# A change to a kernel

A Trainium2 kernel in raw Bass for eight cores. Each change is traced through the code before it is run; then its result is given, and at the end why.

## The inputs

From the reference program:

~~~python
D_MODEL = 1024
BATCH = 1
SEQ = 1024
DEPTH = 2
N_MIXERS = 3
ROPE_THETA = 500000.0
EPS = 1e-6
BLOCK = 128
A_HEADS = 16
A_KV_HEADS = 4
A_HEAD_DIM = D_MODEL // A_HEADS
A_ROT_DIM = A_HEAD_DIM // 4
A_WINDOW = 128
B_CONV_WIDTH = 3
C_HEADS = 16
C_NOPE_DIM = 64
C_ROPE_DIM = 32
C_V_DIM = 64
C_Q_RANK = 384
C_KV_RANK = 256
D_FF = ((8 * D_MODEL + 767) // 768) * 256
N_LAYERS_A = (DEPTH + N_MIXERS - 1) // N_MIXERS
N_LAYERS_B = (DEPTH + N_MIXERS - 2) // N_MIXERS
N_LAYERS_C = DEPTH // N_MIXERS
kernel_name = 'hybrid_swa_sink_shortconv_mla_swiglu'
_drawn_inputs = setup_inputs
def setup_inputs(seed: int = 0) -> dict:
    key = jax.random.key(seed)
    ks = jax.random.split(key, 24)
    d = D_MODEL
    out_scale = (2 * DEPTH) ** -0.5
    qkv_width = (A_HEADS + 2 * A_KV_HEADS) * A_HEAD_DIM
    dqk = C_NOPE_DIM + C_ROPE_DIM
    return {
        'x': _normal(ks[0], (BATCH, SEQ, d), 1.0),
        'positions': jax.random.randint(ks[1], (BATCH, 1), 0, 4096, dtype=jnp.int32) + jnp.arange(SEQ, dtype=jnp.int32)[None, :],
        'mix_norm': 1.0 + _normal(ks[2], (DEPTH, d), 0.02),
        'ffn_norm': 1.0 + _normal(ks[3], (DEPTH, d), 0.02),
        'a_w_qkv': _normal(ks[4], (N_LAYERS_A, d, qkv_width), d ** -0.5),
        'a_q_norm': 1.0 + _normal(ks[5], (N_LAYERS_A, A_HEAD_DIM), 0.02),
        'a_k_norm': 1.0 + _normal(ks[6], (N_LAYERS_A, A_HEAD_DIM), 0.02),
        'a_sinks': _normal(ks[7], (N_LAYERS_A, A_HEADS), 0.5),
        'a_w_o': _normal(ks[8], (N_LAYERS_A, A_HEADS * A_HEAD_DIM, d), (A_HEADS * A_HEAD_DIM) ** -0.5 * out_scale),
        'b_w_in': _normal(ks[9], (N_LAYERS_B, d, 3 * d), d ** -0.5),
        'b_conv_w': _normal(ks[10], (N_LAYERS_B, B_CONV_WIDTH, d), B_CONV_WIDTH ** -0.5),
        'b_w_out': _normal(ks[11], (N_LAYERS_B, d, d), d ** -0.5 * out_scale),
        'c_w_down': _normal(ks[12], (N_LAYERS_C, d, C_Q_RANK + C_KV_RANK + C_ROPE_DIM), d ** -0.5),
        'c_q_a_norm': 1.0 + _normal(ks[13], (N_LAYERS_C, C_Q_RANK), 0.02),
        'c_kv_a_norm': 1.0 + _normal(ks[14], (N_LAYERS_C, C_KV_RANK), 0.02),
        'c_w_q_up': _normal(ks[15], (N_LAYERS_C, C_Q_RANK, C_HEADS * dqk), C_Q_RANK ** -0.5),
        'c_w_kv_up': _normal(ks[16], (N_LAYERS_C, C_KV_RANK, C_HEADS * (C_NOPE_DIM + C_V_DIM)), C_KV_RANK ** -0.5),
        'c_q_norm': 1.0 + _normal(ks[17], (N_LAYERS_C, dqk), 0.02),
        'c_k_norm': 1.0 + _normal(ks[18], (N_LAYERS_C, dqk), 0.02),
        'c_w_o': _normal(ks[19], (N_LAYERS_C, C_HEADS * C_V_DIM, d), (C_HEADS * C_V_DIM) ** -0.5 * out_scale),
        'f_w_gate_up': _normal(ks[20], (DEPTH, d, 2 * D_FF), d ** -0.5),
        'f_w_down': _normal(ks[21], (DEPTH, D_FF, d), D_FF ** -0.5 * out_scale),
    }
def setup_inputs(seed=0):
    import zlib
    import numpy as np
    out = dict(_drawn_inputs(seed))
    spreads = {}
    factors = {'mix_norm': 3.528, 'ffn_norm': 4.784, 'a_q_norm': 8.0, 'a_k_norm': 8.0, 'a_sinks': 29.915}
    for name, (base, spread) in spreads.items():
        noise = np.random.default_rng([zlib.crc32(name.encode()), seed]).standard_normal(out[name].shape)
        drawn = base * np.exp(spread * noise) if base else spread * noise
        out[name] = jnp.asarray(drawn.astype(out[name].dtype))
    for name, factor in factors.items():
        out[name] = (out[name] * factor).astype(out[name].dtype)
    return out
~~~

## The kernel

This version passes the check below. Parts that the changes do not touch are left out, as marked.

~~~python
import concourse.bass as bass
import numpy as np
from concourse import mybir
F32 = mybir.dt.float32
F32R = mybir.dt.float32r
I32 = mybir.dt.int32
ALU = mybir.AluOpType
ACT = mybir.ActivationFunctionType
N_CORES = 8
P = 128
D = 1024
S = 1024
KT = D // P
OWN = S // N_CORES
CW = 3
HALO = CW - 1
EPS = 1e-6
FF = ((8 * D + 767) // 768) * 256
FF_TILES = FF // P
# ... lines 20 to 25 left out
FULL = OWN + HALO
CTX = FULL + WINDOW
T_CTX, T_FULL, T_OWN = slice(0, CTX), slice(CTX - FULL, CTX), slice(CTX - OWN, CTX)
QB = FULL // 2
# ... lines 30 to 33 left out
PIECE = 2048
# ... lines 35 to 40 left out
DN0 = GU0 + FF_TILES
CU = DN0 + FF_TILES // 2
BB = CU + KT
OUT = BB + KT // 2
GU1 = OUT + KT // 2
DN1 = GU1 + FF_TILES
N_PIECES = DN1 + FF_TILES // 2
PER_PIECE = PIECE // P
SLOTS = 13
RING = 4
AHEAD = RING
E_CU, E_BB = FF_TILES, FF_TILES + KT
MUL_FFN1, MUL_CONV = FF_TILES + KT // 2, FF_TILES
FF_PAIRS = FF_TILES // 2
# ... lines 55 to 59 left out
G_COLS = G_INV + 1
C_ID, C_PERM, C_ONE, C_HALF, C_MASK = 0, P, 2 * P, 2 * P + 1, 2 * P + 4
C_COLS = C_MASK + 2 * KB
HALF_X, HALF_W = PER_HALF * CTX, PER_HALF * 2 * P
# ... lines 64 to 69 left out
PASSES = ((0, 0), (0, 1), (1, 0))
class Sums:
    def __init__(self, first, kt, stage, before, banks):
        self.first, self.kt, self.stage, self.before, self.banks = first, kt, stage, before, banks
        self.pieces = KT * kt // PER_PIECE
    def at_piece_end(self, m):
        return self.kt * (m + 1) % PER_PIECE == 0
    def ended(self, m):
        if self.at_piece_end(m):
            return True, self.first + self.kt * (m + 1) // PER_PIECE
        return False, self.before + sum(not self.at_piece_end(i) for i in range(m + 1))
# ... lines 81 to 87 stand in the diff
        e = 2.0 ** (np.floor(np.log2(abs(x))) - bits + 1)
        out.append(np.round(x / e) * e)
        x -= out[-1]
    return out
TWO_PI = parts_of(2 * np.pi, 8, 4)
def head_of(i, t, half):
    return (2 * (i // 2) + half) * GRP + (i % 2) * 2 + t
def decoder_kernel(nc, ctx, t, out):
    base = (nc.sbuf_base + 127) // 128 * 128
    at = [0]
    def sb(name, shape, dt, over=None):
        size = int(np.prod(shape)) * 4
        offset = at[0] if over is None else over
        if over is None:
            at[0] += (size + 31) // 32 * 32
        return nc.alloc_sbuf_tensor_at(name, [P] + shape, dt, offset=int(base + offset))
    RAW = [sb(f"RAW{s}", [PIECE], F32) for s in range(SLOTS)]
    W_LO = [sb(f"W_LO{s}", [PIECE], F32R, over=4 * PIECE * s) for s in range(SLOTS)]
    W_HI = sb("W_HI", [RING, PIECE], F32R)
    first_at = []
    FIRST, XH, WK = [], [], []
    for h in range(2):
        first_at.append(at[0])
        FIRST.append(sb(f"FIRST{h}", [FIRST_COLS[h]], F32))
        WK.append(FIRST[h][:, 0:HALF_W].rearrange("p (k n) -> p k n", n=2 * P))
        XH.append(FIRST[h][:, HALF_W:HALF_W + HALF_X].rearrange("p (k n) -> p k n", n=CTX))
    GT = FIRST[0][:, HALF_W + HALF_X:HALF_W + HALF_X + G_COLS]
    xsq_at = at[0]
    XSQ = sb("XSQ", [KT, CTX], F32)
    PT = sb("PT", [3, 2, 4 * QB], F32, over=xsq_at)
    PAIR_ROW = (2 * CTX * 4 + 31) // 32 * 32
    h_at = at[0]
    H = sb("H", [KT, CTX], F32)
    HR = sb("HR", [2, KT, OWN], F32R, over=h_at)
    o_at = at[0]
    OH = sb("OH", [4, 2, FULL], F32)
    at[0] = o_at + 7424
    ROW = (CTX * 4 + 31) // 32 * 32
    ANG = sb("ANG", [2, CTX], F32, over=o_at)
    POSF, TURNS = sb("POSF", [CTX], F32, over=o_at + 3 * ROW), sb("TURNS", [CTX], F32, over=o_at + 4 * ROW)
    COS, SIN, RSB = sb("COS", [CTX], F32), sb("SIN", [CTX], F32), sb("RSB", [CTX], F32)
    TABLES = sb("TABLES", [C_AT + C_COLS], F32)
    CONST, POSI = TABLES[:, C_AT:C_AT + C_COLS], TABLES[:, 0:CTX].bitcast(I32)
    NEGS = sb("NEGS", [4 * N_UNITS], F32)
    FETCH = sb("FETCH", [1], F32)
    MH, NS = sb("MH", [12], F32), sb("NS", [2, 12], F32)
    NQ, NEGG = sb("NQ", [2], F32), sb("NEGG", [1], F32)
    KNS, QNS = sb("KNS", [2, 12], F32), sb("QNS", [4, 2, 8], F32)
    STAT = sb("STAT", [3, 5, 4], F32)
    attention = at[0]
    K2 = sb("K2", [2, CTX], F32, over=xsq_at + PAIR_ROW)
    KSQ = sb("KSQ", [2, CTX], F32, over=o_at + 5 * ROW)
    KG, K1, KR, VT = (sb(n, [2, CTX], F32) for n in "KG K1 KR VT".split())
    VTOK = sb("VTOK", [4, HKV * HD], F32, over=first_at[0])
    QSQ, Q1 = sb("QSQ", [2, 2, FULL], F32, over=first_at[1]), sb("Q1", [2, FULL], F32, over=first_at[1] + 4 * 4 * FULL)
    QG, Q2 = sb("QG", [2, 2, FULL], F32), sb("Q2", [2, FULL], F32)
    QR = sb("QR", [4, 2, FULL], F32)
    PR = sb("PR", [3, 4, KB], F32)
    at[0] = attention
    a_at = at[0]
    AR = sb("AR", [FF_TILES, 2, OWN], F32R)
    A = sb("A", [FF_TILES, FULL], F32, over=a_at)
# ... lines 150 to 155 stand in the diff
    IDN, PERM = CONST[:, C_ID:C_ID + P], CONST[:, C_PERM:C_PERM + P]
    ONE, HALVES = CONST[:, C_ONE:C_ONE + 1], CONST[:, C_HALF:C_HALF + 2]
    def sem(name):
        return ctx.enter_context(nc.semaphore(name))
    first_in, k_used, zeros_set = [sem(f"first_in{h}") for h in range(2)], sem("k_used"), sem("zeros_set")
    stg = [sem(f"stg{s}") for s in range(SLOTS)]
    s_tables, s_out = sem("s_tables"), sem("s_out")
    w_hi, w_split, w_used = sem("w_hi"), sem("w_split"), sem("w_used")
    mh_set, ang, trig, negs = sem("mh_set"), sem("ang"), sem("trig"), sem("negs")
    n_sq, n_acc, n_ss, n_mean, n_pow, n_bc, n_rs, n_hi, n_lo = (sem("n_" + s) for s in "sq acc ss mean pow bc rs hi lo".split())
    k_g, k_sq, k_ss, k_mean, k_pow, k_bc, k_rot, k_1, k_2, k_t, k_r = (
        sem("k_" + s) for s in "g sq ss mean pow bc rot 1 2 t r".split())
    q_g, q_sq, q_ss, q_mean, q_pow, q_rot, q_1, q_2, q_r = (sem("q_" + s) for s in "g sq ss mean pow rot 1 2 r".split())
    v_ev, v_tr, v_tok = sem("v_ev"), sem("v_tr"), sem("v_tok")
    a_sc, a_ttr, a_nm, a_exp, a_den, a_inv, a_pn, a_pt, a_ptc, a_pv = (
        sem("a_" + s) for s in "sc ttr nm exp den inv pn pt ptc pv".split())
    o_out, o_sum, x_add = sem("o_out"), sem("o_sum"), sem("x_add")
    e_rs = sem("e_rs")
# ... lines 174 to 185 stand in the diff
    NORM_BANK = 4
# ... lines 187 to 192 stand in the diff
        return s.stop - s.start
    def q_off(tile, qt):
        return tile * FULL + qt * QB
    def sync_program(sp):
        for h in range(2):
            sp.dma_start(FIRST[h][:], t[f"first{h}"]).then_inc(first_in[h], 16)
        sp.dma_start(TABLES[:], t["tables"]).then_inc(s_tables, 16)
        for p in range(N_PIECES):
            if p >= SLOTS:
                sp.wait_ge(w_used, p - SLOTS + 1)
            sp.dma_start(RAW[p % SLOTS][:], t["weights"][p]).then_inc(stg[p % SLOTS], 16)
        for h in range(2):
            sp.wait_ge(out_ready, h + 1)
            sp.dma_start(out[:, HALF_D[h]], XT[:, HALF_D[h]]).then_inc(s_out, 16)
        sp.wait_ge(s_out, 32)
    def tensor_program(pe):
        mm = nc.tensor.matmul
        def norm_stats(n):
            tok, nb = NORM_TOKENS[n], NORM_BLOCKS[n]
            w, bank = width(tok) // nb, NORM_BANK if n else START_NORM
            pe.wait_ge(n_acc, SQ_STEPS + (KT - 1) * n)
            for b in range(nb):
                c0 = tok.start + b * w
                i = mm(PS[0:w, bank, 400 + b:401 + b], XSQ[:, 0, c0:c0 + w], ONE, start=True, stop=True)
            if n == 0:
                for qt in range(2):
                    c0 = T_FULL.start + qt * QB
                    i = mm(PS[0:QB, bank, 404 + qt:405 + qt], XSQ[:, 0, c0:c0 + QB], ONE, start=True, stop=True)
            i.then_inc(n_ss, 1)
        def norm_spread(n):
            tok, nb = NORM_TOKENS[n], NORM_BLOCKS[n]
            w, bank = width(tok) // nb, NORM_BANK if n else START_NORM
            pe.wait_ge(n_pow, n + 1)
            for b in range(nb):
                i = mm(PS[:, bank, b * w:(b + 1) * w], NS[0:w, 1, b:b + 1].broadcast_to([w, P]), IDN[0:w, 0:w],
                       start=True, stop=True)
            i.then_inc(n_bc, 1)
        def product(p, bank, col, tok, fresh=None, at=0):
            n = width(tok)
            for k in range(KT):
                if fresh is not None:
                    pe.wait_ge(n_hi, KT * fresh + k + 1)
                c = k * 256 + col
                i = mm(PS[:, bank, at:at + n], RAW[p % SLOTS][:, c:c + P], H[:, k, tok], start=(k == 0), stop=(k == KT - 1))
            return i
        def down_part(sums, m, first, end, operand, n, ready):
            for k in range(first, end):
                q = m * sums.kt + k
                p, c = sums.first + q // PER_PIECE, q % PER_PIECE * P
                if q % PER_PIECE == 0:
                    loaded(p)
                if m == 0 or first or end < sums.kt:
                    pe.wait_ge(*ready(k))
                i = mm(PS[:, sums.banks[m % 3], 0:n], RAW[p % SLOTS][:, c:c + P], operand(k),
                       start=(k == 0), stop=(k == sums.kt - 1))
                if q % PER_PIECE == PER_PIECE - 1:
                    i.then_inc(w_used, 1)
                elif k == sums.kt - 1:
                    i.then_inc(d_done, 1)
        def down(sums, operand, n, ready, first=0):
            for m in range(first, KT):
                if m >= 3:
                    pe.wait_ge(x_add, KT * sums.stage + m - 2)
                down_part(sums, m, 0, sums.kt, operand, n, ready)
# ... lines 257 to 263 stand in the diff
                if k % PER_HALF == 0:
                    pe.wait_ge(first_in[k // PER_HALF], 16)
                for tile in range(2):
                    i = mm(PS[:, tile, 0:CTX], WK[k // PER_HALF][:, k % PER_HALF, tile * P:(tile + 1) * P], H[:, k, T_CTX],
                           start=(k == 0), stop=(k == KT - 1))
            i.then_inc(k_used, 1)
        def keys_rotated():
            pe.wait_ge(s_tables, 16)
            pe.wait_ge(k_g, 1)
            for tile in range(2):
                i = mm(PS[:, PT_BANKS[tile], 0:CTX], PERM, KG[:, tile, :], start=True, stop=True)
            i.then_inc(k_rot, 1)
        def keys_stats():
            pe.wait_ge(k_sq, 1)
            for b in range(3):
                for tile in range(2):
                    c = 4 * b + 2 * tile
                    i = mm(PS[0:KBLK, K_STATS, c:c + 2], KSQ[:, tile, b * KBLK:(b + 1) * KBLK], HALVES, start=True, stop=True)
            i.then_inc(k_ss, 1)
        def keys_spread():
            pe.wait_ge(k_2, 1)
            pe.wait_ge(k_pow, 1)
            for tile in range(2):
                for b in range(3):
                    for half in range(2):
                        c = 4 * b + 2 * tile + half
                        f = KNS[0:KBLK, 1, c:c + 1].broadcast_to([KBLK, HD])
                        i = mm(PS[HD * half:HD * half + HD, PT_BANKS[tile], b * KBLK:(b + 1) * KBLK], f, IDN[0:KBLK, 0:KBLK],
                               start=True, stop=True)
            i.then_inc(k_bc, 1)
        def queries(i, tile):
# ... lines 295 to 301 left out
            m = product(TQ[i], Q_BANKS[i], tile * P, T_FULL, at=tile * FULL)
            if tile:
                m.then_inc(w_used, 1)
# ... lines 305 to 314 left out
        def context_values(tile):
# ... lines 316 to 318 left out
            else:
                pe.wait_ge(n_rs, 1)
# ... lines 321 to 323 left out
            if tile:
                i.then_inc(w_used, 1)
# ... lines 326 to 373 left out
        def attended(i, first, end):
# ... lines 375 to 377 left out
            for m in range(first, end):
# ... lines 379 to 382 left out
                for t in range(2):
                    c, at = t * D + m * P, m % 3 * FULL
                    j = mm(PS[:, OUT_BANKS[b], at:at + FULL], RAW[(TO + i) % SLOTS][:, c:c + P], OH[:, i, t, :],
                           start=(i == 0 and t == 0 and m % 3 == 0), stop=(i == 3 and t == 1 and m in (2, 5, KT - 1)))
                if m == KT - 1:
                    j.then_inc(w_used, 1)
# ... lines 389 to 451 left out
        def gated(p, e, cols, tok, norm=None, between=None):
            loaded(p)
            if e >= E_BB + 3:
                pe.wait_ge(mul_done, MUL_CONV + e - E_BB - 2)
            elif e >= 3:
                pe.wait_ge(e_rs, e - 2)
            product(p, SETS[e % 3], cols[0], tok, norm)
# ... lines 459 to 479 stand in the diff
                pe.wait_ge(n_mean, 4)
            if q >= 2:
                pe.wait_ge(act_lo, q - 1)
# ... lines 483 to 512 stand in the diff
            last = n == FF_TILES // 2 - 1
            for f, h in [(0, 0), (1, 0), (0, 1), (1, 1)]:
                k = 2 * n + f
                pe.wait_ge(act_lo, n + 1)
                for w, a in PASSES:
                    c = f * D + h * (D // 2)
                    i = mm(PS[:, Y_BANK + h, :], AR[:, k, a, :], weight(p, w)[:, c:c + D // 2],
                           start=(k == 0 and (w, a) == PASSES[0]), stop=(k == FF_TILES - 1 and (w, a) == PASSES[-1]))
                if last and (f, h) == (1, 0):
                    i.then_inc(y_half, 1)
            i.then_inc(w_used, 1)
            if n == 0:
                inner_transposed(FF_PAIRS - 1)
    def scalar_program(act):
        def op(dst, src, f=ACT.Copy, **kw):
            return nc.scalar.activation(dst, src, f, **kw)
        def split_hi(p):
# ... lines 530 to 541 stand in the diff
        def down(sums):
            for i in range(sums.pieces):
                for m in sums.tiles_of(i):
                    act.wait_ge(x_add, KT * sums.stage + m + 1)
                    operand_hi(sums.stage + 1, m)
        act.wait_ge(mh_set, 1)
        op(FETCH[:], MH[:, 0:1])
        for h in range(2):
            act.wait_ge(first_in[h], 16)
            for k in range(PER_HALF * h, PER_HALF * (h + 1)):
                operand_hi(0, k)
        def queries_taken(i):
            act.wait_ge(w_used, TQ[i] + 1)
# ... lines 555 to 561 left out
            op(QG[:, i % 2, :, :], q, scale=NEGG[:]).then_inc(q_g, 1)
            op(QSQ[:, i % 2, :, :], q, ACT.Square).then_inc(q_sq, 1)
        act.wait_ge(k_used, 1)
        op(KG[:], PS[:, 0:2, 0:CTX], scale=GT[:, G_K:G_K + 1]).then_inc(k_g, 1)
        op(KSQ[:], PS[:, 0:2, 0:CTX], ACT.Square).then_inc(k_sq, 1)
# ... lines 567 to 576 left out
        def exponentials(u):
            act.wait_ge(a_nm, u + 1)
            for j in range(4):
                op(PR[0:QB, u % 3, j, :], PR[0:QB, u % 3, j, :], ACT.Exp, scale=-1.0, bias=STAT[0:QB, u % 3, 0, j:j + 1],
                   accum_out=STAT[0:QB, u % 3, 2, j:j + 1])
# ... lines 582 to 614 left out
        for m in range(KT):
            act.wait_ge(x_add, m + 1)
            operand_hi(1, m)
        for j in range(FF_TILES):
# ... lines 619 to 621 left out
            if j >= 2:
                act.wait_ge(mul_done, j - 1)
            op(SG[:, j % 2, 0:FULL], SUM[:, j % 2, 0, :], ACT.Silu).then_inc(silu_done, 1)
        down(SUMS_F0)
        def first_tap(j):
            act.wait_ge(z_done, j + 1)
            if j:
                act.wait_ge(y_step, CW * j)
            op(Y[:, j, :], Z[:, j % 2, 0:OWN], scale=GT[:, G_CONV + j:G_CONV + j + 1]).then_inc(y_step, 1)
        for j in range(KT):
            if j:
# ... lines 633 to 644 stand in the diff
        act.wait_ge(n_pow, 4)
        for q in range(FF_PAIRS):
            p = GU1 + 2 * q
# ... lines 648 to 663 stand in the diff
                transposed_hi(FF_PAIRS - 1)
    def vector_program(dve):
        tt, ts, stt = nc.vector.tensor_tensor, nc.vector.tensor_scalar, nc.vector.scalar_tensor_tensor
# ... lines 667 to 674 stand in the diff
            dve.wait_ge(n_ss, n + 1)
            bank = NORM_BANK if n else START_NORM
            i = ts(NS[0:w, 0, 0:nb], PS[0:w, bank, 400:400 + nb], 1.0 / D, EPS, ALU.mult, ALU.add)
            if n == 0:
                i = ts(NQ[0:QB, :], PS[0:QB, bank, 404:406], 1.0 / D, EPS, ALU.mult, ALU.add)
# ... lines 680 to 687 stand in the diff
        r, quarter = ANG[:, 0, :], ANG[:, 1, :]
        reduction = [lambda: nc.vector.tensor_copy(POSF[:], POSI[:]),
                     lambda: ts(r, POSF[:], GT[:, G_INV:G_INV + 1], None, ALU.mult),
                     lambda: ts(TURNS[:], r, 1 / (2 * np.pi), None, ALU.mult),
                     lambda: ts(TURNS[:], TURNS[:], ROUND, None, ALU.add),
                     lambda: ts(TURNS[:], TURNS[:], -ROUND, None, ALU.add)]
        for part in TWO_PI:
            reduction.append(lambda part=part: stt(r, TURNS[:], -float(part), r, ALU.mult, ALU.add))
        reduction += [lambda: ts(r, r, PI_IN, -PI_IN, ALU.min, ALU.max),
                      lambda: stt(quarter, r, -1.0, r, ALU.mult, ALU.max),
                      lambda: ts(quarter, quarter, -1.0, float(np.float32(np.pi / 2)), ALU.mult, ALU.add)]
# ... lines 699 to 707 left out
        while half > 1:
# ... lines 709 to 713 left out
            tt(XSQ[:, 0:half, :], XSQ[:, 0:half, :], XSQ[:, half:2 * half, :], ALU.add).then_inc(n_acc, 1)
        def keys_sine():
            dve.wait_ge(trig, 2)
            dve.wait_ge(k_rot, 1)
            tt(K2[:], PS[:, PT_BANKS[0]:PT_BANKS[1] + 1, 0:CTX], SIN[:].unsqueeze(1).broadcast_to([P, 2, CTX]),
               ALU.mult).then_inc(k_2, 1)
        def keys_mean():
            dve.wait_ge(n_mean, 1)
            dve.wait_ge(k_ss, 1)
            by_block = "p (b c) -> p b c"
            stt(KNS[0:KBLK, 0, :].rearrange(by_block, b=3), NS[0:KBLK, 0, 0:3].unsqueeze(2).broadcast_to([KBLK, 3, 4]), HD * EPS,
                PS[0:KBLK, K_STATS, 0:12].rearrange(by_block, b=3), ALU.mult, ALU.add).then_inc(k_mean, 1)
        def keys_added():
            dve.wait_ge(k_1, 1)
            dve.wait_ge(k_2, 1)
            tt(K1[:], K1[:], K2[:], ALU.add).then_inc(k_t, 1)
        def keys_normed():
            dve.wait_ge(k_t, 1)
            dve.wait_ge(k_bc, 1)
            stt(KR[:], K1[:], float(HD ** 0.5), PS[:, PT_BANKS[0]:PT_BANKS[1] + 1, 0:CTX], ALU.mult, ALU.mult).then_inc(k_r, 1)
        def queries_sine(i):
# ... lines 735 to 737 left out
            tt(Q2[:], PS[:, Q_BANKS[i], 0:2 * FULL].rearrange("p (t n) -> p t n", t=2),
               SIN[:, T_FULL].unsqueeze(1).broadcast_to([P, 2, FULL]), ALU.mult).then_inc(q_2, 1)
        def queries_mean(i):
            by_block = "p (b c) -> p b c"
            stt(QNS[0:QB, i, 0, :].rearrange(by_block, b=2), NQ[0:QB, :].unsqueeze(2).broadcast_to([QB, 2, 4]), HD * EPS,
                PS[0:QB, Q_BANKS[i], 400:408].rearrange(by_block, b=2), ALU.mult, ALU.add).then_inc(q_mean, 1)
        def queries_added(i):
            dve.wait_ge(q_1, i + 1)
            dve.wait_ge(q_2, i + 1)
            tt(QR[:, i, :, :], Q1[:], Q2[:], ALU.add).then_inc(q_r, 1)
# ... lines 748 to 751 left out
        def context_scaled():
            dve.wait_ge(w_used, TV + 1)
            dve.wait_ge(n_rs, 1)
            tt(VT[:], PS[:, 2:4, 0:CTX], RSB[:].unsqueeze(1).broadcast_to([P, 2, CTX]), ALU.mult).then_inc(v_ev, 1)
# ... lines 756 to 761 left out
        def masked(u):
# ... lines 763 to 767 left out
            for j in range(4):
                half, qt = j // 2, j % 2
                f = 4 * qt + 2 * tile + half
                nc.vector.tensor_tensor_reduce(
                    out=PR[0:QB, u % 3, j, :], in0=PS[0:QB, S_BANKS[half], qt * KB:(qt + 1) * KB],
                    in1=CONST[0:QB, C_MASK + qt * KB:C_MASK + (qt + 1) * KB], scale=QNS[0:QB, i, 1, f:f + 1],
                    scalar=NEGS[0:QB, 4 * u + j:4 * u + j + 1], op0=ALU.add, op1=ALU.min,
                    accum_out=STAT[0:QB, u % 3, 0, j:j + 1]).then_inc(a_ttr, 1)
            dve.wait_ge(a_ttr, 4 * (u + 1))
            tt(STAT[0:QB, u % 3, 1, :], STAT[0:QB, u % 3, 0, :], NEGS[0:QB, 4 * u:4 * u + 4], ALU.subtract).then_inc(a_nm, 1)
        def denominators(u):
            dve.wait_ge(a_exp, u + 1)
            tt(STAT[0:QB, u % 3, 2, :], STAT[0:QB, u % 3, 2, :], STAT[0:QB, u % 3, 3, :], ALU.add).then_inc(a_den, 1)
# ... lines 781 to 797 left out
            masked(u)
            denominators(u)
        def down(sums, tok):
            n = width(tok)
            for i in range(sums.pieces):
                for m in sums.tiles_of(i):
# ... lines 804 to 812 stand in the diff
            dve.wait_ge(w_used, p + 1)
            tt(SUM[:, e % 2, :, :], PS[:, SETS[e % 3]:SETS[e % 3] + 2, 0:FULL],
               RSB[:, T_FULL].unsqueeze(1).broadcast_to([P, 2, FULL]), ALU.mult).then_inc(e_rs, 1)
        for b, tiles in enumerate(OUT_TILES):
            dve.wait_ge(*((o_sum, 1), (o_sum, 2), (w_used, TO + 4))[b])
            for h in range(2):
                ms = [m for m in range(tiles.start, tiles.stop) if m // PER_HALF == h]
                if ms:
                    x = XH[h][:, ms[0] % PER_HALF:ms[-1] % PER_HALF + 1, T_FULL]
                    at, n = ms[0] % 3 * FULL, len(ms)
                    tt(x, x, PS[:, OUT_BANKS[b], at:at + n * FULL].rearrange("p (m n) -> p m n", n=FULL), ALU.add).then_inc(x_add, n)
        norm_mean(1)
        for j in range(FF_TILES):
            if j >= 2:
                dve.wait_ge(mul_done, j - 1)
            scaled(GU0 + j, j, 1 if j == 0 else None)
            dve.wait_ge(silu_done, j + 1)
            tt(A[:, j, :], SG[:, j % 2, 0:FULL], SUM[:, j % 2, 1, :], ALU.mult).then_inc(mul_done, 1)
        down(SUMS_F0, T_FULL)
        norm_mean(2)
        def taps(j):
            for i in range(1, CW):
                dve.wait_ge(y_step, CW * j + i)
                tap = GT[:, G_CONV + i * KT + j:G_CONV + i * KT + j + 1]
                stt(Y[:, j, :], Z[:, j % 2, i:i + OWN], tap, Y[:, j, :], ALU.mult, ALU.add).then_inc(y_step, 1)
        for j in range(KT):
            if j >= 2:
                dve.wait_ge(z_done, j - 1)
            scaled(CU + j, E_CU + j, 2 if j == 0 else None)
# ... lines 842 to 848 stand in the diff
            dve.wait_ge(w_used, BB + c + 1)
            dve.wait_ge(y_rs, 2 * c + 2)
# ... lines 851 to 863 stand in the diff
                split_lo(p + AHEAD)
                transposed_lo(q - 1)
            dve.wait_ge(silu_done, FF_TILES + q + 1)
            if q >= 2:
                dve.wait_ge(t_done, q - 1)
            stt(A32[:, q % 2, :, :].rearrange("p f n -> p (f n)"), PS[:, q % 4, 2 * P:4 * P], NS[:, 1, 0:1], SG[:, q % 2, :],
                ALU.mult, ALU.mult).then_inc(mul_done, 1)
            if q == 0:
                split_lo(p + AHEAD)
            split_lo(p + 1 + AHEAD)
        for n in range(FF_TILES // 2):
            split_lo(DN1 + n + AHEAD)
            if n == 0:
                transposed_lo(FF_PAIRS - 1)
        for h in range(2):
            dve.wait_ge(*((y_half, 1), (w_used, N_PIECES))[h])
            tt(XT[:, HALF_D[h]], XT[:, HALF_D[h]], PS[:, Y_BANK + h, :], ALU.add).then_inc(out_ready, 1)
    def pool_program(pool):
        tt, ts = nc.gpsimd.tensor_tensor, nc.gpsimd.tensor_scalar
# ... lines 883 to 885 left out
        def squares(n, k):
            tok = NORM_TOKENS[n]
            tt(XSQ[:, k, tok], x_of(k)[:, tok], x_of(k)[:, tok], ALU.mult).then_inc(n_sq, 1)
        def norm_pow(n):
            nb = NORM_BLOCKS[n]
            w = width(NORM_TOKENS[n]) // nb
            pool.wait_ge(n_mean, n + 1)
            tt(NS[0:w, 1, 0:nb], NS[0:w, 0, 0:nb], MH[0:w, 0:nb], ALU.pow).then_inc(n_pow, 1)
# ... lines 894 to 897 left out
        def queries_cosine(i):
# ... lines 899 to 901 left out
            tt(Q1[:], QG[:, i % 2, :, :], COS[:, T_FULL].unsqueeze(1).broadcast_to([P, 2, FULL]), ALU.mult).then_inc(q_1, 1)
        def queries_power(i):
            pool.wait_ge(q_mean, i + 1)
            tt(QNS[0:QB, i, 1, :], QNS[0:QB, i, 0, :], MH[0:QB, 0:8], ALU.pow).then_inc(q_pow, 1)
        def normed(u):
            pool.wait_ge(a_inv, u + 1)
            tt(PR[0:QB, u % 3, :, :], PR[0:QB, u % 3, :, :], STAT[0:QB, u % 3, 4, :].unsqueeze(2).broadcast_to([QB, 4, KB]),
               ALU.mult).then_inc(a_pn, 1)
        pool.wait_ge(k_g, 1)
        pool.wait_ge(trig, 2)
        tt(K1[:], KG[:], COS[:].unsqueeze(1).broadcast_to([P, 2, CTX]), ALU.mult).then_inc(k_1, 1)
        pool.wait_ge(k_mean, 1)
        tt(KNS[0:KBLK, 1, :], KNS[0:KBLK, 0, :], MH[0:KBLK, :], ALU.pow).then_inc(k_pow, 1)
        queries_cosine(0)
        norm_pow(0)
# ... lines 917 to 929 left out
        def down_squares(stage):
            n, tok = stage + 1, NORM_TOKENS[stage + 1]
            for m in range(KT):
                pool.wait_ge(x_add, KT * stage + m + 1)
                squares(n, m)
                if m:
                    pool.wait_ge(n_sq, KT * n + m + 1)
                    if m > 1:
                        pool.wait_ge(n_acc, SQ_STEPS + (KT - 1) * (n - 1) + m - 1)
                    tt(XSQ[:, 0, tok], XSQ[:, 0, tok], XSQ[:, m, tok], ALU.add).then_inc(n_acc, 1)
            norm_pow(stage + 1)
        down_squares(0)
        down_squares(1)
        def conv_scaled(j):
            pool.wait_ge(y_step, CW * (j + 1))
            tt(Y[:, j, :], Y[:, j, :], RSB[:, T_OWN], ALU.mult).then_inc(y_rs, 1)
        for j in range(KT):
            e = E_CU + j
            pool.wait_ge(e_rs, e + 1)
            if j >= 2:
                pool.wait_ge(y_step, CW * (j - 1))
            tt(Z[:, j % 2, :], SUM[:, e % 2, 0, :], SUM[:, e % 2, 1, :], ALU.mult).then_inc(z_done, 1)
# ... lines 952 to 958 stand in the diff
    block.scalar(scalar_program)
    block.vector(vector_program)
    block.tensor(tensor_program)
def by_rows(w):
    return w.reshape(-1, P, w.shape[1]).transpose(1, 0, 2).reshape(P, -1)
def in_turn(w):
    tiles = w.reshape(-1, P, KT, P).transpose(1, 2, 0, 3).reshape(P, -1)
    return list(tiles.reshape(P, -1, PIECE).transpose(1, 0, 2))
def weight_pieces(a_w_qkv, a_w_o, b_w_in, b_w_out, f_w_gate_up, f_w_down):
    pieces = [None] * N_PIECES
    def cols(w, at, n):
        return w[:, at:at + n]
    wqkv, wo, win, wout = a_w_qkv[0], a_w_o[0], b_w_in[0], b_w_out[0]
    kv = HKV * HD
    pieces[TV] = by_rows(cols(wqkv, HQ * HD + kv, kv))
    order = []
    for i in range(4):
        heads = [head_of(i, t, half) for t in range(2) for half in range(2)]
        pieces[TQ[i]] = by_rows(np.concatenate([cols(wqkv, h * HD, HD) for h in heads], 1))
        order += heads
    wo = np.concatenate([wo[h * HD:(h + 1) * HD] for h in order], 0)
    for i in range(4):
        pieces[TO + i] = by_rows(wo[2 * P * i:2 * P * (i + 1)])
# ... lines 982 to 996 stand in the diff
    inv = np.float32(THETA) ** (-np.arange(0, ROT, 2, dtype=np.float32) / np.float32(ROT))
    for head in range(0, P, HD):
        c[head:head + ROT, 0] = np.tile(inv, 2)
    return c
def shape_constants(core):
    c = np.zeros((P, C_COLS), np.float32)
# ... lines 1003 to 1010 left out
    for qt in range(2):
        key_token = core * OWN - (CTX - OWN) + KEY0 + QB * qt + k
# ... lines 1013 to 1015 left out
def kernel(x, positions, mix_norm, ffn_norm, a_w_qkv, a_q_norm, a_k_norm, a_sinks, a_w_o, b_w_in, b_conv_w, b_w_out,
# ... lines 1017 to 1027 left out
    before = CTX - OWN
    xt = np.concatenate([np.zeros((D, before), np.float32), asnp(x)[0].T], 1)
    pos = np.concatenate([np.zeros(before, np.int32), asnp(positions)[0]])
    maps = []
    for core in range(N_CORES):
        c0 = core * OWN
# ... lines 1034 to 1051 left out
~~~

## The check

Each version is built for the chip and then run in the instruction-level simulator with its race detector on. The run must end, and the outputs must be finite and agree with the reference within bounds. A version can fail by a data race, a semaphore race, a deadlock, NaN or inf, wrong values, a read of memory that it has not written, or a refusal by the build. The simulator fills memory that was never written with NaN and refuses most reads of bytes that still belong to an earlier tile.

## Change 1, to the kernel above

~~~diff
--- before.py
+++ after.py
@@ -81,7 +81,7 @@
     def tiles_of(self, i):
         return [m for m in range(KT) if (self.kt * (m + 1) - 1) // PER_PIECE == i]
 SUMS_F0 = Sums(DN0, FF_TILES, 1, 0, (5, 6, 7))
-SUMS_C = Sums(OUT, KT, 2, SUMS_F0.ended(KT - 2)[1], (5, 6, 7))
+OUT_AT = FF_TILES - KT
 def parts_of(x, bits, n):
     out = []
     for _ in range(n):
@@ -150,6 +150,8 @@
     SUM = sb("SUM", [2, 2, FULL], F32)
     A32, SG = sb("A32", [2, 2, OWN], F32, over=first_at[0]), sb("SG", [2, 2 * OWN], F32, over=first_at[1])
     XT = sb("XT", [D], F32, over=xsq_at + PAIR_ROW)
+    XSQ2 = sb("XSQ2", [D // 2], F32, over=xsq_at)
+    SS = sb("SS", [2], F32)
     Y = sb("Y", [KT, OWN], F32, over=o_at)
     Z = sb("Z", [2, FULL], F32, over=first_at[1] + 2080)
     PS = nc.alloc_psum_tensor("PS", [P, 8, 512], F32)
@@ -174,12 +176,14 @@
     silu_done, mul_done, act_hi, act_lo = sem("silu_done"), sem("mul_done"), sem("act_hi"), sem("act_lo")
     z_done, y_step, y_rs, d_done = sem("z_done"), sem("y_step"), sem("y_rs"), sem("d_done")
     xt_tr, xt_done, t_done, y_half, out_ready = sem("xt_tr"), sem("xt_done"), sem("t_done"), sem("y_half"), sem("out_ready")
+    c_hi, c_lo, o_half, xt_sum, xn_tr, xt_sq = (sem(n) for n in "c_hi c_lo o_half xt_sum xn_tr xt_sq".split())
     S_BANKS, PT_BANKS, O_BANK = (0, 1), (4, 5), 6
     K_STATS, START_NORM = 2, 3
     Q_BANKS = (7, 6, 7, 3)
     OUT_BANKS = (2, 7, 3)
     OUT_TILES = (slice(0, 3), slice(3, 6), slice(6, KT))
     SETS = (0, 2, 5)
+    XT_BANKS, N_BANKS = (7, 4), (4, 5)
     NORM_TOKENS = (T_CTX, T_FULL, T_FULL, T_OWN)
     NORM_GAIN = (G_MIX, G_FFN, G_MIX + KT, G_FFN + KT)
     NORM_BLOCKS = (3, 2, 2, 1)
@@ -187,6 +191,8 @@
     T_BANKS, Y_BANK = (4, 5), 6
     HALF_D = (slice(0, D // 2), slice(D // 2, D))
     KBLK = CTX // 3
+    def sum_tile(k):
+        return PS[:, N_BANKS[k // 2 % 2], k % 2 * P:(k % 2 + 1) * P]
     def x_of(k):
         return XH[k // PER_HALF][:, k % PER_HALF]
     def width(s):
@@ -257,7 +263,7 @@
         def loaded(p):
             pe.wait_ge(stg[p % SLOTS], 16 * (p // SLOTS + 1))
         def split(p):
-            pe.wait_ge(w_split, p - GU1 + 1)
+            pe.wait_ge(w_split, p - OUT + 1)
         def keys():
             for k in range(KT):
                 pe.wait_ge(n_hi, k + 1)
@@ -459,21 +465,44 @@
             if between:
                 between()
             product(p, SETS[e % 3] + 1, cols[1], tok).then_inc(w_used, 1)
+        def own_transposed():
+            pe.wait_ge(n_rs, 3)
+            for m in range(KT):
+                i = nc.tensor.transpose(PS[:, XT_BANKS[m // 4], m % 4 * P:(m % 4 + 1) * P], x_of(m)[:, T_OWN], IDN)
+            i.then_inc(xt_tr, 1)
         def gated_tiles(first, e, count, tok, norm=None):
             for j in range(count):
                 beside = (lambda: norm_stats(norm), lambda: norm_spread(norm))[j - 1] if norm and 1 <= j < 3 else None
+                if norm == 2 and j == KT // 2:
+                    beside = own_transposed
                 gated(first + j, e + j, (0, P), tok, norm if j == 0 else None, beside)
         gated_tiles(GU0, 0, FF_TILES, T_FULL, 1)
         pe.wait_ge(e_rs, FF_TILES - 1)
         down(SUMS_F0, lambda k: A[:, k, :], FULL, lambda k: (mul_done, k + 1))
         gated_tiles(CU, E_CU, KT, T_FULL, 2)
         gated_tiles(BB, E_BB, KT // 2, T_OWN)
-        c_operand = (lambda k: A[:, k, 0:OWN], OWN, lambda k: (mul_done, MUL_CONV + k // 2 + 1))
+        def weight(p, w):
+            return W_LO[p % SLOTS][:] if w else W_HI[:, (p - OUT) % RING, :]
+        def sum_transposed(h):
+            pe.wait_ge(xt_sum, h + 1)
+            pe.wait_ge(*((xt_done, 2), (n_lo, 4))[h])
+            for k in range(4 * h, 4 * h + 4):
+                i = nc.tensor.transpose(sum_tile(k), XT[:, k * P:(k + 1) * P], IDN)
+            i.then_inc(xn_tr, 1)
         pe.wait_ge(mul_done, MUL_CONV + 3)
-        for first, end in ((0, KT - 2), (KT - 2, KT)):
-            for m in range(3):
-                down_part(SUMS_C, m, first, end, *c_operand)
-        down(SUMS_C, *c_operand, 3)
+        for c in range(4):
+            h, p = c // 2, OUT + c
+            split(p)
+            for k in range(4 * (c % 2), 4 * (c % 2) + 4):
+                if h == 0:
+                    pe.wait_ge(c_lo, k // 2 + 1)
+                for w, a in PASSES:
+                    at = k % 4 * (D // 2)
+                    i = mm(PS[:, Y_BANK + h, :], AR[:, OUT_AT + k, a, :], weight(p, w)[:, at:at + D // 2],
+                           start=(k == 0 and (w, a) == PASSES[0]), stop=(k == KT - 1 and (w, a) == PASSES[-1]))
+            i.then_inc(w_used, 1)
+            if c == 2:
+                sum_transposed(0)
         def inner_transposed(q):
             pe.wait_ge(mul_done, MUL_FFN1 + q + 1)
             if q == 0:
@@ -483,30 +512,29 @@
             for f in range(2):
                 i = nc.tensor.transpose(PS[:, T_BANKS[q % 2], f * P:(f + 1) * P], A32[:, q % 2, f, :], IDN)
             i.then_inc(t_done, 1)
-        def weight(p, w):
-            return W_LO[p % SLOTS][:] if w else W_HI[:, (p - GU1) % RING, :]
-        for q in range(FF_PAIRS):
+        def pair_half(p, q, h):
+            split(p)
+            if q >= 4 and h == 0:
+                pe.wait_ge(mul_done, MUL_FFN1 + q - 3)
+            for k in range(KT // 2 * h, KT // 2 * (h + 1)):
+                if q == 0:
+                    pe.wait_ge(n_lo, k + 1)
+                for w, a in PASSES:
+                    c = 4 * P * (k % (KT // 2))
+                    i = mm(PS[:, q % 4, :], HR[:, a, k, :], weight(p, w)[:, c:c + 4 * P],
+                           start=(k == 0 and (w, a) == PASSES[0]), stop=(k == KT - 1 and (w, a) == PASSES[-1]))
+            i.then_inc(w_used, 1)
+        pair_half(GU1, 0, 0)
+        sum_transposed(1)
+        pair_half(GU1 + 1, 1, 0)
+        pair_half(GU1 + 2, 0, 1)
+        pair_half(GU1 + 3, 1, 1)
+        inner_transposed(0)
+        for q in range(2, FF_PAIRS):
             for h in range(2):
-                p = GU1 + 2 * q + h
-                split(p)
-                if q >= 4 and h == 0:
-                    pe.wait_ge(mul_done, MUL_FFN1 + q - 3)
-                for k in range(KT // 2 * h, KT // 2 * (h + 1)):
-                    if q == 0:
-                        pe.wait_ge(n_lo, k + 1)
-                    for w, a in PASSES:
-                        c = 4 * P * (k % (KT // 2))
-                        i = mm(PS[:, q % 4, :], HR[:, a, k, :], weight(p, w)[:, c:c + 4 * P],
-                               start=(k == 0 and (w, a) == PASSES[0]), stop=(k == KT - 1 and (w, a) == PASSES[-1]))
-                i.then_inc(w_used, 1)
-                if q and h == 0:
+                pair_half(GU1 + 2 * q + h, q, h)
+                if h == 0:
                     inner_transposed(q - 1)
-            if q == 0:
-                norm_stats(3)
-                for m in range(KT):
-                    i = nc.tensor.transpose(PS[:, Y_BANK + m // 4, m % 4 * P:(m % 4 + 1) * P], x_of(m)[:, T_OWN], IDN)
-                i.then_inc(xt_tr, 1)
-        pe.wait_ge(xt_done, 1)
         for n in range(FF_TILES // 2):
             p = DN1 + n
             split(p)
@@ -530,12 +558,13 @@
             if p >= N_PIECES:
                 return
             act.wait_ge(stg[p % SLOTS], 16 * (p // SLOTS + 1))
-            if p >= GU1 + RING:
+            if p >= OUT + RING:
                 act.wait_ge(w_used, p - RING + 1)
-            op(W_HI[:, (p - GU1) % RING, :], RAW[p % SLOTS][:]).then_inc(w_hi, 1)
+            op(W_HI[:, (p - OUT) % RING, :], RAW[p % SLOTS][:]).then_inc(w_hi, 1)
         def operand_hi(n, k):
             tok, g = NORM_TOKENS[n], NORM_GAIN[n] + k
-            op(HR[:, 0, k, :] if n == 3 else H[:, k, tok], x_of(k)[:, tok], scale=GT[:, g:g + 1]).then_inc(n_hi, 1)
+            x = sum_tile(k) if n == 3 else x_of(k)[:, tok]
+            op(HR[:, 0, k, :] if n == 3 else H[:, k, tok], x, scale=GT[:, g:g + 1]).then_inc(n_hi, 1)
         def factors(n):
             act.wait_ge(n_bc, n + 1)
             op(RSB[:, NORM_TOKENS[n]], PS[:, NORM_BANK if n else START_NORM, 0:width(NORM_TOKENS[n])]).then_inc(n_rs, 1)
@@ -633,12 +662,37 @@
                 first_tap(j - 1)
             if j == 0:
                 factors(2)
+            if j == KT // 2 + 1:
+                act.wait_ge(xt_tr, 1)
+                for h in range(2):
+                    op(XT[:, HALF_D[h]], PS[:, XT_BANKS[h], :]).then_inc(xt_done, 1)
             if j >= KT - 2:
-                split_hi(GU1 + j - (KT - 2))
+                split_hi(OUT + j - (KT - 2))
         first_tap(KT - 1)
-        for c in range(2, RING):
-            split_hi(GU1 + c)
-        down(SUMS_C)
+        def conv_hi(c):
+            act.wait_ge(mul_done, MUL_CONV + c + 1)
+            op(AR[:, OUT_AT + 2 * c:OUT_AT + 2 * c + 2, 0, :], A[:, 2 * c:2 * c + 2, 0:OWN]).then_inc(c_hi, 1)
+        def sum_squared(h):
+            act.wait_ge(xt_sum, h + 1)
+            op(XSQ2[:], XT[:, HALF_D[h]], ACT.Square, scale=D ** -0.5, accum_out=SS[:, h:h + 1]).then_inc(xt_sq, 1)
+        def normed_hi(h):
+            act.wait_ge(xn_tr, h + 1)
+            for k in range(4 * h, 4 * h + 4):
+                operand_hi(3, k)
+        split_hi(OUT + 2)
+        conv_hi(0)
+        split_hi(OUT + 3)
+        conv_hi(1)
+        conv_hi(2)
+        conv_hi(3)
+        split_hi(GU1)
+        split_hi(GU1 + 1)
+        sum_squared(0)
+        normed_hi(0)
+        split_hi(GU1 + 2)
+        split_hi(GU1 + 3)
+        normed_hi(1)
+        sum_squared(1)
         def transposed_hi(q):
             act.wait_ge(t_done, q + 1)
             op(AR[:, 2 * q:2 * q + 2, 0, :], PS[:, T_BANKS[q % 2], 0:2 * P].rearrange("p (f n) -> p f n", f=2)).then_inc(act_hi, 1)
@@ -648,16 +702,13 @@
             if q:
                 split_hi(p + AHEAD)
                 transposed_hi(q - 1)
-            act.wait_ge(w_used, p + 2)
+            act.wait_ge(w_used, p + (2 if q else 3))
             if q >= 2:
                 act.wait_ge(mul_done, MUL_FFN1 + q - 1)
             op(SG[:, q % 2, :], PS[:, q % 4, 0:2 * P], ACT.Silu, scale=NS[:, 1, 0:1]).then_inc(silu_done, 1)
             if q == 0:
                 split_hi(p + AHEAD)
             split_hi(p + 1 + AHEAD)
-            if q == 1:
-                act.wait_ge(xt_tr, 1)
-                op(XT[:].rearrange("p (h n) -> p h n", h=2), PS[:, Y_BANK:Y_BANK + 2, :]).then_inc(xt_done, 1)
         for n in range(FF_TILES // 2):
             split_hi(DN1 + n + AHEAD)
             if n == 0:
@@ -667,8 +718,8 @@
         def split_lo(p):
             if p >= N_PIECES:
                 return
-            dve.wait_ge(w_hi, p - GU1 + 1)
-            tt(W_LO[p % SLOTS][:], RAW[p % SLOTS][:], W_HI[:, (p - GU1) % RING, :].bitcast(F32), ALU.subtract).then_inc(w_split, 1)
+            dve.wait_ge(w_hi, p - OUT + 1)
+            tt(W_LO[p % SLOTS][:], RAW[p % SLOTS][:], W_HI[:, (p - OUT) % RING, :].bitcast(F32), ALU.subtract).then_inc(w_split, 1)
         def norm_mean(n):
             nb = NORM_BLOCKS[n]
             w = width(NORM_TOKENS[n]) // nb
@@ -680,8 +731,8 @@
             i.then_inc(n_mean, 1)
         def operand_lo(k):
             g = NORM_GAIN[3] + k
-            dve.wait_ge(n_hi, KT * 3 + k + 1)
-            stt(HR[:, 1, k, :], x_of(k)[:, T_OWN], GT[:, g:g + 1], HR[:, 0, k, :].bitcast(F32), ALU.mult, ALU.subtract).then_inc(n_lo, 1)
+            dve.wait_ge(n_hi, KT * 3 + k // 2 * 2 + 2)
+            stt(HR[:, 1, k, :], sum_tile(k), GT[:, g:g + 1], HR[:, 0, k, :].bitcast(F32), ALU.mult, ALU.subtract).then_inc(n_lo, 1)
         dve.wait_ge(first_in[0], 16)
         ts(NEGS[:], GT[:, G_SINK:G_SINK + 4 * N_UNITS], -1.0, None, ALU.mult).then_inc(negs, 1)
         ts(NEGG[:], GT[:, G_Q:G_Q + 1], -1.0, None, ALU.mult).then_inc(negs, 1)
@@ -804,9 +855,6 @@
                     piece_ended, count = sums.ended(m)
                     dve.wait_ge(w_used if piece_ended else d_done, count)
                     tt(x_of(m)[:, tok], x_of(m)[:, tok], PS[:, sums.banks[m % 3], 0:n], ALU.add).then_inc(x_add, 1)
-                if sums is SUMS_C:
-                    for m in sums.tiles_of(i):
-                        operand_lo(m)
         def scaled(p, e, norm=None):
             if norm:
                 dve.wait_ge(n_rs, norm + 1)
@@ -842,7 +890,11 @@
             if j:
                 taps(j - 1)
             if j >= KT - 2:
-                split_lo(GU1 + j - (KT - 2))
+                split_lo(OUT + j - (KT - 2))
+        def conv_lo(c):
+            dve.wait_ge(c_hi, c + 1)
+            tt(AR[:, OUT_AT + 2 * c:OUT_AT + 2 * c + 2, 1, :], A[:, 2 * c:2 * c + 2, 0:OWN],
+               AR[:, OUT_AT + 2 * c:OUT_AT + 2 * c + 2, 0, :].bitcast(F32), ALU.subtract).then_inc(c_lo, 1)
         for c in range(KT // 2):
             if c == 0:
                 taps(KT - 1)
@@ -851,13 +903,28 @@
             b = SETS[(E_BB + c) % 3]
             tt(A[:, 2 * c:2 * c + 2, 0:OWN], PS[:, b:b + 2, 0:OWN], Y[:, 2 * c:2 * c + 2, :], ALU.mult).then_inc(mul_done, 1)
             if c < 2:
-                split_lo(GU1 + 2 + c)
-        down(SUMS_C, T_OWN)
+                split_lo(OUT + 2 + c)
+            conv_lo(c)
+        def summed(h):
+            dve.wait_ge(w_used, OUT + 2 * h + 2)
+            tt(XT[:, HALF_D[h]], XT[:, HALF_D[h]], PS[:, Y_BANK + h, :], ALU.add).then_inc(xt_sum, 1)
+        dve.wait_ge(xt_done, 2)
+        split_lo(GU1)
+        summed(0)
+        for k in range(4):
+            operand_lo(k)
+        split_lo(GU1 + 1)
+        summed(1)
+        split_lo(GU1 + 2)
+        for k in range(4, KT):
+            operand_lo(k)
+        split_lo(GU1 + 3)
+        dve.wait_ge(xt_sq, 2)
+        ts(NS[:, 0, 0:1], SS[:, 0:1], SS[:, 1:2], EPS, ALU.add, ALU.add).then_inc(n_mean, 1)
         def transposed_lo(q):
             dve.wait_ge(act_hi, q + 1)
             tt(AR[:, 2 * q:2 * q + 2, 1, :], PS[:, T_BANKS[q % 2], 0:2 * P].rearrange("p (f n) -> p f n", f=2),
                AR[:, 2 * q:2 * q + 2, 0, :].bitcast(F32), ALU.subtract).then_inc(act_lo, 1)
-        norm_mean(3)
         for q in range(FF_PAIRS):
             p = GU1 + 2 * q
             if q:
@@ -952,7 +1019,7 @@
             if j:
                 conv_scaled(j - 1)
         conv_scaled(KT - 1)
-        down_squares(2)
+        norm_pow(3)
     block = ctx.enter_context(nc.Block())
     block.sync(sync_program)
     block.gpsimd(pool_program)
@@ -982,15 +1049,17 @@
     for j in range(FF_TILES):
         pieces[GU0 + j] = by_rows(np.concatenate([cols(f_w_gate_up[0], j * P, P), cols(f_w_gate_up[0], FF + j * P, P)], 1))
     for q in range(FF_PAIRS):
+        at = (GU1 + q, GU1 + q + 2) if q < 2 else (GU1 + 2 * q, GU1 + 2 * q + 1)
         pair = np.concatenate([cols(f_w_gate_up[1], 2 * q * P, 2 * P), cols(f_w_gate_up[1], FF + 2 * q * P, 2 * P)], 1)
-        pieces[GU1 + 2 * q], pieces[GU1 + 2 * q + 1] = by_rows(pair[:D // 2]), by_rows(pair[D // 2:])
+        pieces[at[0]], pieces[at[1]] = by_rows(pair[:D // 2]), by_rows(pair[D // 2:])
     pieces[DN0:DN0 + FF_TILES // 2] = in_turn(f_w_down[0])
     pieces[DN1:DN1 + FF_TILES // 2] = list(by_rows(f_w_down[1]).reshape(P, -1, PIECE).transpose(1, 0, 2))
     for j in range(KT):
         pieces[CU + j] = by_rows(np.concatenate([cols(win, D + j * P, P), cols(win, 2 * D + j * P, P)], 1))
     for c in range(KT // 2):
         pieces[BB + c] = by_rows(cols(win, 2 * P * c, 2 * P))
-    pieces[OUT:OUT + KT // 2] = in_turn(wout)
+    for c in range(4):
+        pieces[OUT + c] = by_rows(wout[D // 2 * (c % 2):D // 2 * (c % 2 + 1), D // 2 * (c // 2):D // 2 * (c // 2 + 1)])
     return np.stack(pieces), by_rows(cols(wqkv, HQ * HD, kv)).reshape(P, 2, HALF_W)
 def frequencies():
     c = np.zeros((P, 1), np.float32)
~~~

### Trace

1. The hunks in order.
 - `SUMS_C` goes; `OUT_AT = FF_TILES - KT` = 22-8 = 14.
 - New `XSQ2` (2048 bytes at `xsq_at`), `SS`, six semaphores, `XT_BANKS` (7,4), `N_BANKS` (4,5), `sum_tile`.
 - The split counters and the `W_HI` ring now start at `OUT`.
 - PE: `own_transposed` at CU j=4, out-projection token-major into banks 6/7, `sum_transposed`, `pair_half` in order (0,0),(1,0),(0,1),(1,1). `norm_stats(3)` goes.
 - ACT: XT copy at j=5, `conv_hi`, `sum_squared`, `normed_hi`, new silu wait for q=0.
 - DVE: `operand_lo` from PSUM, `conv_lo`, `summed`, mean from `SS`.
 - Pool: `down_squares(2)` becomes `norm_pow(3)`.
 - Host: piece order of GU1 and layout of OUT.

2. Overlays. FULL=130 and CTX=258, so PAIR_ROW is 2080. XSQ2 takes 0..2048 and XT takes 2080..6176, which are disjoint. Both lie over XSQ (8256 bytes). Could Pool or PE still use XSQ when ACT writes XT at j=5? ACT ran `factors(2)` at j=0 behind `n_bc` 3, which follows `n_pow` 3, `n_mean`, `n_ss` and all of the stage's `n_acc`. XSQ is dead by then.
 A takes 22*520=11440 bytes, and AR tile 14 begins at 14*1024=14336. `conv_hi` writing AR[14..21] while reading A[0..7] therefore touches no A byte. A32 and SG lie in the 4096-byte WK areas, clear of XH.

3. `own_transposed`. `pe.wait_ge(n_rs, 3)` follows ACT's read of bank 4 in `factors(2)`. Bank 7 last held down tiles m=2,5. The first CU product waited for `n_hi` up to 24, each after its `x_add`, so DVE has read them. The set at e=26 is banks 5,6, so 4 and 7 are free. ACT at j=5 needs `xt_tr` 1. PE reaches that point after `e_rs` 24, which is CU tile 1, so no cycle forms. Halves: m 0..3 go to bank 7 and XT half 0, m 4..7 to bank 4 and half 1.

4. Out-projection. PE waits for `mul_done` 25, so BB c=2 (e=32, banks 5,6) has been read. Bank 7 is written at c=2; is ACT's XT read over? PE waited for `c_lo` 4 at c=1; `c_lo` follows `c_hi`, issued by ACT after that copy, and ScalarE is strict FIFO. Weights: piece c holds rows 512*(c%2) and columns 512*(c//2); PE uses k=4*(c%2).. and bank 6+c//2, offset k%4*512. It matches. The start and stop flags are on k=0 first pass and k=7 last pass, one open group per bank.

5. Conv split. DVE at c=0: mul (23), `split_lo(OUT+2)` needs `w_hi` 3, `conv_lo(0)` needs `c_hi` 1. ACT: `split_hi(OUT+2)`, `conv_hi(0)` at `mul_done` 23, then OUT+3. DVE c=1 needs `w_hi` 4, given before `conv_hi(1)`. PE's BB c=3 needs `mul_done` 23. It runs through to c=3.

6. Could the middle deadlock?
 - ACT `split_hi(GU1)` needs `w_used` OUT+1, and PE reaches that with `c_lo` 1,2.
 - DVE: `xt_done` 2, `split_lo(GU1)` (`w_hi` 5), `summed(0)` at `w_used` OUT+2.
 - PE c=2, then `sum_transposed(0)` with `xt_sum` 1 and `xt_done` 2.
 - ACT: GU1+1 at `w_used` OUT+2, `sum_squared(0)`, `normed_hi(0)` at `xn_tr` 1.
 - DVE: `operand_lo` 0..3, `split_lo(GU1+1)`, `summed(1)` at `w_used` OUT+4.
 - PE: c=3, `pair_half(GU1,0,0)` at `w_split` 5 and `n_lo` 4, `sum_transposed(1)` at `xt_sum` 2, GU1+1 at `w_split` 6.
 - ACT: GU1+2 and GU1+3 need `w_used` OUT+3 and OUT+4, then `normed_hi(1)`, `sum_squared(1)`.
 - DVE: `split_lo(GU1+2)`, `operand_lo` 4..7, `split_lo(GU1+3)`, `xt_sq` 2.
 - PE: GU1+2 needs `w_split` 7 and `n_lo` 8.
 Every wait has its producer ahead of it.

7. Banks 4 and 5 in that stretch. k=0,1 are in bank 4, k=2,3 in bank 5, k=4,5 in 4, k=6,7 in 5. DVE waits for `KT * 3 + k // 2 * 2 + 2`, so ACT has finished both tiles of the bank before DVE reads it. PE rewrites them only after `n_lo` 4. `inner_transposed(0)` writes bank 4 after PE passed `n_lo` 8. `summed(0)` reads bank 6 while PE writes 7. The conflict rule is met.

8. FFN loop. Banks 0..3 were last read by mul c=3, covered by `c_lo` 4. Silu q=0 waits for `w_used` GU1+3, the count after the third half, which is (0,1). For q=1, p=GU1+2 and the wait is GU1+4, after (1,1). Host pieces: q=0 at GU1, GU1+2; q=1 at GU1+1, GU1+3. Agreement. `inner_transposed(0)` needs `mul_done` 27, and DVE gives it after silu 23. At q=2, `inner_transposed(1)` needs 28; ACT first does `split_hi(GU1+6)` at `w_used` GU1+3 and `transposed_hi(0)` at `t_done` 1. q=10: its transpose comes in the down loop, as `n == 0` has it. Ring slot (p-OUT)%4 is released by `w_used` p-3.

9. Norm. Square with scale 1/32 sums x²/D per token, as tokens are the partitions; the two halves plus EPS make the mean. `n_mean` becomes 4 and Pool's `norm_pow(3)` gives `n_pow` 4. NS[:,0,0:1] was last read by Pool before `n_pow` 3, long ordered. The scalar pointer SS[:,1:2] is fp32 and legal, and `xt_sq` 2 covers both accumulators. SS, like the printed STAT accumulators, relies on `accum_out` delivering the sum of its own instruction. The Trainium skill does not say whether the slot must be cleared; what can be seen is that `exponentials` writes STAT row 2 with the same argument.

10. XT uses. The final add follows DVE's own `xt_sq` 2 wait and PE's transposes, seen through `n_hi`. HR overlays H, whose last PE read is in the BB products, before `xn_tr` 1. Removing `pe.wait_ge(xt_done, 1)` is harmless: PE passed `xt_done` 2 and `xt_sum` 2, so banks 6 and 7 are free.

11. XSQ2 is written twice by ACT with no wait on `xt_sq` 1 between. Is that an unordered write pair? The PSUM page of the Trainium skill makes this queue strict FIFO. Between the two stand `n_hi` 25..28, then DVE `n_lo` 4, PE `xn_tr` 2 and ACT's own wait for it. Increments issued after the first write return to ACT before the second. Nobody reads XSQ2.

12. `SS` adds 32 bytes to the layout that starts again at `attention`, and the visible semaphores come to about 90. `x_add` stage 2 and `d_done` of SUMS_C lose both waits and increments; the remaining ones belong to SUMS_F0.

13. No fault was found. The riskiest access is the reuse of banks 4 and 5 by `sum_transposed(1)` while ACT and DVE read `sum_tile`, closed by `((xt_done, 2), (n_lo, 4))[h]`. The residual doubt is the double XSQ2 write. The forecast is a pass.

Verdict before the run: it passes the check (chance of passing: 84 in 100).

### Result

The version passed the check. It also gave the right result on a Trainium2 chip.

## Why change 1 passed

A near version failed with a data race:

~~~text
PsumBankConflict: PSUM bank conflict (core 0): DVE READ(PS) and the earlier Activation READ(PS) both use PSUM bank 4, partitions 0-31, and nothing orders them: the earlier instruction is Activation instruction #142 and engine DVE is only synchronized with Activation instructions through #139.
Prior Instruction I-751 : ACT Activation out=[dt.float32r@HR_81_set+384:[[2048, 128], [1, 128]]] in=[dt.float32@PS_set+2432:[[4096, 128], [1, 128]], 0, dt.float32@FIRST0_76_set+2083:[[2147, 128], [1, 1]], 0] func=ActivationFunctionType.Copy  update:S[n_hi]++1
[cut]
~~~

From that version to this one:

~~~diff
--- before.py
+++ after.py
@@ -192,4 +192,6 @@
     HALF_D = (slice(0, D // 2), slice(D // 2, D))
     KBLK = CTX // 3
+    def sum_tile(k):
+        return PS[:, N_BANKS[k // 2 % 2], k % 2 * P:(k % 2 + 1) * P]
     def x_of(k):
         return XH[k // PER_HALF][:, k % PER_HALF]
@@ -484,8 +486,7 @@
         def sum_transposed(h):
             pe.wait_ge(xt_sum, h + 1)
-            if h == 0:
-                pe.wait_ge(xt_done, 2)
+            pe.wait_ge(*((xt_done, 2), (n_lo, 4))[h])
             for k in range(4 * h, 4 * h + 4):
-                i = nc.tensor.transpose(PS[:, N_BANKS[h], k % 4 * P:(k % 4 + 1) * P], XT[:, k * P:(k + 1) * P], IDN)
+                i = nc.tensor.transpose(sum_tile(k), XT[:, k * P:(k + 1) * P], IDN)
             i.then_inc(xn_tr, 1)
         pe.wait_ge(mul_done, MUL_CONV + 3)
@@ -563,5 +564,5 @@
         def operand_hi(n, k):
             tok, g = NORM_TOKENS[n], NORM_GAIN[n] + k
-            x = PS[:, N_BANKS[k // 4], k % 4 * P:(k % 4 + 1) * P] if n == 3 else x_of(k)[:, tok]
+            x = sum_tile(k) if n == 3 else x_of(k)[:, tok]
             op(HR[:, 0, k, :] if n == 3 else H[:, k, tok], x, scale=GT[:, g:g + 1]).then_inc(n_hi, 1)
         def factors(n):
@@ -702,5 +703,5 @@
                 split_hi(p + AHEAD)
                 transposed_hi(q - 1)
-            act.wait_ge(w_used, p + (3 if q == 0 else 4 if q == 1 else 2))
+            act.wait_ge(w_used, p + (2 if q else 3))
             if q >= 2:
                 act.wait_ge(mul_done, MUL_FFN1 + q - 1)
@@ -731,6 +732,6 @@
         def operand_lo(k):
             g = NORM_GAIN[3] + k
-            dve.wait_ge(n_hi, KT * 3 + k + 1)
-            stt(HR[:, 1, k, :], PS[:, N_BANKS[k // 4], k % 4 * P:(k % 4 + 1) * P], GT[:, g:g + 1], HR[:, 0, k, :].bitcast(F32), ALU.mult, ALU.subtract).then_inc(n_lo, 1)
+            dve.wait_ge(n_hi, KT * 3 + k // 2 * 2 + 2)
+            stt(HR[:, 1, k, :], sum_tile(k), GT[:, g:g + 1], HR[:, 0, k, :].bitcast(F32), ALU.mult, ALU.subtract).then_inc(n_lo, 1)
         dve.wait_ge(first_in[0], 16)
         ts(NEGS[:], GT[:, G_SINK:G_SINK + 4 * N_UNITS], -1.0, None, ALU.mult).then_inc(negs, 1)
~~~

The weakest place is the new sharing of PSUM by ACT and DVE: `operand_hi(3, k)` and `operand_lo(k)` both read the transposed sums. The PSUM page decides it: two engines may not access one bank and quadrant together, reads against reads included.

The near version put tiles 0 to 3 all in bank 4 (`N_BANKS[k // 4]`) and let DVE start at `KT * 3 + k + 1`. The message names ACT #142, reading `PS_set+2432` and writing `HR_81_set+384`. Since 2432 = 4*512 + 3*128 and 384 = 3*128, this is k=3 in bank 4. DVE was ordered only through #139, likely k=0, so its read is likely `operand_lo(0)` after `n_hi` 25; the message gives DVE no number.

Here `sum_tile` puts two tiles in each bank, in turn 4, 5, 4, 5, and `KT * 3 + k // 2 * 2 + 2` makes DVE wait for both: 26, 28, 30, 32. While DVE reads bank 4, ACT can only be in bank 5 or done. Rewriting by `sum_transposed(1)` comes after `n_lo` 4, which `pair_half(GU1, 0, 0)` already waits for and the new tuple repeats. The new wait without the new layout is not run. The diff also changes the silu wait, which has no part in the reported conflict: for q=1 the near version waited for `w_used` GU1+6, which PE gives only after `inner_transposed(1)`, and that waits for the product made from this same silu. By reading, this is a second fault, a deadlock that the message does not report. This version also gave the right result on the chip.

The trace in hindsight. Step 7 decided it: DVE waits until ACT has finished both tiles of a bank. Two steps are false in a detail. Step 12 gives the remaining `x_add` increments to `SUMS_F0`, but the `OUT_TILES` loop of the attention output also increments `x_add` (stage 0); the removed stage 2 is still gone whole. Step 8: "Banks 0..3 were last read by mul c=3"; c=3 has e=33 and reads banks 0 and 1, while banks 2 and 3 were last read by c=1 (e=31). `c_lo` 4 covers both, so its conclusion stands. Step 13 names the PE rewrite as the riskiest access, but its wait repeats `n_lo` 4 from `pair_half`; the shared reads of step 7 were the sharper risk. The pass settles for these runs the `accum_out` doubt of step 9, and the checker accepts the two XSQ2 writes of step 11. Step 9 rested on an unstated `accum_out` rule.

To carry over. When a change lets ScalarE and VectorE both read tiles packed in one PSUM bank, check that each wait of the second reader covers the first reader's last access to that bank, not just the same tile.
